# A change to a kernel

A Trainium2 kernel in raw Bass. Each change is traced through the code before it is run; then its result is given, and at the end why.

## The inputs

From the reference program:

~~~python
D_MODEL = 1024
BATCH = 1
SEQ = 512
DEPTH = 1
HEAD_DIM = 64
D_ATTN = D_MODEL // 2
D_RWKV = D_MODEL - D_ATTN
D_MIX = D_ATTN + D_RWKV
N_ATTN_HEADS = D_ATTN // HEAD_DIM
N_RWKV_HEADS = D_RWKV // HEAD_DIM
DILATED_BRANCHES = ((128, 1), (512, 4), (2048, 16))
Q_BLOCK = 128
LORA_DECAY = 32
LORA_AAA = 32
LORA_MV = 32
LORA_GATE = 96
D_FF = 4 * D_MODEL
NORM_EPS = 1e-6
GN_EPS = 64e-5
N_SHIFT = 3 * D_RWKV + LORA_DECAY + LORA_AAA + LORA_GATE
N_COLS_FIRST = 3 * D_ATTN + N_SHIFT
N_COLS_REST = N_COLS_FIRST + LORA_MV
N_ATTN_HEADS_2 = 8
ATTN_WIDTH = N_ATTN_HEADS_2 * HEAD_DIM
POOL_WIDTH = D_MODEL - ATTN_WIDTH
POOL_WINDOWS = (2, 4, 8, 16)
N_POOL_GROUPS = len(POOL_WINDOWS)
POOL_GROUP = POOL_WIDTH // N_POOL_GROUPS
IN_WIDTH = 3 * ATTN_WIDTH + POOL_WIDTH
MOBA_BLOCK = 256
MOBA_TOPK = 3
QUERY_CHUNK = 32
D_FF_2 = 4 * D_MODEL
EPS = 1e-6
_drawn_inputs = setup_inputs
def setup_inputs(seed=0):
    out = dict(first_inputs(seed))
    for name, value in second_inputs(seed + 1).items():
        if name != "x":
            out[name + "_2"] = value
    return out
def setup_inputs(seed=0):
    import zlib
    import numpy as np
    out = dict(_drawn_inputs(seed))
    spreads = {}
    factors = {'decay_up': 4.921,
     'aaa_a0': 3.62,
     'gn_w': 3.133,
     'gn_b': 8.0,
     'norm_mix_2': 7.107,
     'pool_scale_2': 21.851,
     'norm_mlp_2': 19.055,
     'norm_final_2': 7.401}
    for name, (base, spread) in spreads.items():
        noise = np.random.default_rng([zlib.crc32(name.encode()), seed]).standard_normal(out[name].shape)
        drawn = base * np.exp(spread * noise) if base else spread * noise
        out[name] = __import__('jax').numpy.asarray(drawn.astype(out[name].dtype))
    for name, factor in factors.items():
        out[name] = (out[name] * factor).astype(out[name].dtype)
    return out
~~~

## The kernel

This version passes the check below. Parts that the changes do not touch are left out, as marked.

~~~python
from contextlib import ExitStack
import numpy as np
import concourse.bass as bass
from concourse import mybir
F32 = mybir.dt.float32
F32R = mybir.dt.float32r
I32 = mybir.dt.int32
ALU = mybir.AluOpType
ACT = mybir.ActivationFunctionType
AX = mybir.AxisListType.X
P = 128
S = 512
TT = S // P
D = 1024
KT = D // P
# ... lines 16 to 21 left out
KH = KT // 2
CH = 64
NB = S // P
GW = 256
# ... lines 26 to 45 left out
def program(nc, a, out):
    with ExitStack() as ctx:
# ... lines 48 to 71 left out
        w_raw = sb("w_raw", [P, 2, KT, GW])
        w_hi = sb("w_hi", [P, 2, KT, GW], F32R)
        w_lo = sb("w_lo", [P, 2, KT, GW], F32R)
# ... lines 75 to 94 left out
        with ExitStack() as s:
            r = held(s)
            h_hi = r("h_hi", [P, KT, S], F32R)
            h_lo = r("h_lo", [P, KT, S], F32R)
# ... lines 99 to 226 left out
        ps = ctx.enter_context(nc.psum_tensor("ps", [P, 8, S], F32))
        kap, rkv = krkv[:, 0:HP, :], krkv[:, HP:4 * HP, :]
        rk, vy = rkv[:, 0:2 * HP, :], rkv[:, 2 * HP:3 * HP, :]
        kr = krkv[:, 0:2 * HP, :].rearrange("q (a p) t -> q p a t", a=2)
        names = (
# ... lines 232 to 238 stand in the diff
            "v_turned", "v_ready", "kap_turned", "kap_ready", "kt_turned", "kt_ready", "bt_turned", "bt_ready",
            "gv_done", "gv_ready", "r0_ready", "t_ready", "m_ready", "q_done", "q_ready", "dt_done",
            "r_turned", "r_final", "wu_done", "wu_ready", "f_done", "f_ready", "yt_done", "yt_ready", "grown", "x_done", "s_ready",
            "y_local", "y_done", "yc_ready", "ysq_ready", "var_ready", "yrs_ready", "yn_ready", "yn_turned", "y_scaled", "y_ready",
            "bias_built", "p_scaled", "s_done", "max_ready", "p_ready", "p_turned", "pt_ready",
            "pv_done", "o1_ready", "o_sd", "o_scaled", "o_turned", "mix_f32", "window_ready", "pooled",
            "wb_hi", "wb_lo", "half_hi", "half_lo", "d_hi", "s_sum", "u_ready", "c_added", "a_ready", "t_sum", "t_pool", "t_hi", "t_lo",
# ... lines 246 to 248 left out
        sm = {n: sem(n) for n in names}
        w_in = [sem("w_in_even"), sem("w_in_odd")]
# ... lines 251 to 270 left out
        PREP_IN = (G_RKV + 3, G_RKV + 5, G_QK1 + 1, G_QK1 + 3)
        N_MIX1, N_FFN1, N_MIX2, N_FFN2 = range(4)
        S_MIX1, S_FFN1, S_MIX2, S_FFN2, S_FINAL = 0, 4, 12, 20, 24
        Q_FFN1, Q_MIX2, Q_FFN2, Q_FINAL = 0, 12, 24, 32
# ... lines 275 to 283 stand in the diff
            return (T_FFN1, T_FFN2)[b] + 20 * q + 2 * u
        def square_at(b, q, u):
            return 32 * b + 8 * q + 2 * u
        def done(g):
            return (2 * g + 5 * sum(group(b, q, u) < g for b in range(2) for q in range(4) for u in seven(q))
# ... lines 289 to 294 stand in the diff
        def blocks(w, u, n, count=1):
# ... lines 296 to 302 stand in the diff
        def pair_at(b, q):
            return 3 * b + q
        def square_slot(u, j):
            return (squares_odd if u % 2 else hsq)[:, j, :]
        def down_block(w, n):
            at_ = {A11: 4, A12: 6, SUM2: 0, SUM1: 2, SUM3: 4, SUM4: 6, A22: 0}[n] * S
            return w[:, at_:at_ + 2 * S].rearrange("q (k n) -> q k n", n=GW)
        def down_raw(b, q, part):
            j, k = divmod(part, 2)
            return w_raw[:, group(b, q, 6 + j) % 2, k::2, :]
        def down_at(b, q, n):
            return 5 * pair_at(b, q) + (A11, SUM2, SUM1, SUM3, SUM4).index(n) + 1
# ... lines 315 to 330 left out
        def landed(g):
            twice = (G_IN2 + n for n, (kind, p) in enumerate(IN2) if kind == "qk")
            return 16 * (g // 2 + 1 + sum(t <= g and t % 2 == g % 2 for t in twice))
# ... lines 334 to 345 left out
        def _(sp):
            def load(g, src, i=None, per=0, n=GW):
                if not (i is None and g < 2):
                    sp.wait_ge(sm["w_lo_ready"], at(g - 1, i, per))
                sp.dma_start(w_raw[:, g % 2, :, 0:n], src.rearrange("(k p) n -> p k n", p=P))\
                    .then_inc(w_in[g % 2], 16)
            def load_x(c):
                sp.dma_start(xn[:, c, :], a["x"][0, rows(c), :]).then_inc(x_in[c], 16)
            def load_gain(dst, src):
                sp.dma_start(dst, src.broadcast_to([P, D])).then_inc(sm["gain_loaded"], 16)
            w1 = a["w_in_first"]
            sp.dma_start(gpre[0:1, :], a["norm_mix_pre"][0:1, :]).then_inc(sm["row_loaded"], 16)
# ... lines 358 to 362 left out
            for name, (row, n) in PAGE.items():
# ... lines 364 to 370 left out
                sp.dma_start(page[row:row + n, :], src).then_inc(sm["page_loaded"], 16)
# ... lines 372 to 374 left out
            for m, src, row in ((0, "decay_up", 0), (1, "aaa_up", 32), (2, "gate_up", 32)):
                lines = a[src].shape[1]
                sp.wait_ge(sm["consts_built"], 2)
                sp.dma_start(lora_up[row:row + lines, m, :], a[src][0]).then_inc(sm["lora_loaded"], 16)
# ... lines 379 to 385 left out
            def load_ffn(b, up, down, gains):
                for q in range(4):
                    g = group(b, q, 0)
                    for u in range(4):
                        if q and u > 1:
                            sp.wait_ge(sm["s_sum"], 4 * seventh(b, q, u - 2) + 4)
                        if u == 0 and q and paired(q - 1):
                            sp.wait_ge(sm["d_sum"], 4 * pair_at(b, q))
                        load(g + u, up[:, q * D + u * GW:q * D + (u + 1) * GW])
                        if b == 0 and (q, u) == (0, 2):
                            for c in range(TT):
                                sp.wait_ge(sm["x_rows_ready"], c + 1)
                                sp.dma_start(out[0, rows(c), :], xn[:, c, :]).then_inc(sm["x_kept"], 16)
                        if b == 0 and (q, u) == (3, 2):
                            sp.wait_ge(sm["mm_done"], done(g))
# ... lines 401 to 407 stand in the diff
                            gains()
            load(G_OUT1, a["w_out"][0][:, 0:GW])
            sp.wait_ge(sm["o_turned"], HP)
            for c in range(1, 3):
                load(G_OUT1 + c, a["w_out"][0][:, cols_of(c)])
            sp.wait_ge(sm["wu_done"], NB)
# ... lines 414 to 416 left out
            sp.wait_ge(sm["y_ready"], NB)
            for t in range(TT):
                load_x(t)
            def gains_mix2():
                sp.wait_ge(sm["squared"], 4 + 2 * HT)
                load_gain(gpost, a["norm_ffn_post"][0:1, :])
                load_gain(gpre, a["norm_mix_2"][0:1, :])
            def gain_final():
                sp.wait_ge(sm["squared"], 4 + 4 * HT)
# ... lines 426 to 430 left out
            for n, (kind, p) in enumerate(IN2):
# ... lines 432 to 434 left out
                else:
                    sp.wait_ge(sm["w_lo_ready"], g - 1)
                    for k in range(2):
                        columns = slice(k * 512 + p * P, k * 512 + (p + 1) * P)
                        sp.dma_start(w_raw[:, g % 2, :, k * P:(k + 1) * P], w2[:, columns].rearrange("(k q) n -> q k n", q=P))\
                            .then_inc(w_in[g % 2], 16)
            for n in range(4):
                g, half, columns = G_OUT2 + n, (n + 1) % 2, slice(n // 2 * 512, n // 2 * 512 + 512)
                sp.wait_ge(sm["w_lo_ready"], g - 1)
                sp.dma_start(wide(w_raw, g), a["w_out_2"][0][half * 512:(half + 1) * 512, columns].rearrange("(k q) n -> q k n", q=P))\
                    .then_inc(w_in[g % 2], 16)
            sp.wait_ge(sm["p_turned"], 8 * H)
            load_gain(gpre, a["norm_mlp_2"][0:1, :])
            load_ffn(1, a["w_up_2"][0], a["w_down_2"][0], gain_final)
            for c in range(TT):
                sp.wait_ge(sm["out_ready"], c + 1)
                if c + 1 < TT:
                    sp.dma_start(out[0, rows(c), :], xn[:, c, :]).then_inc(sm["stored"], 16)
            sp.dma_start(out[0, rows(TT - 1), S:D], xn[:, TT - 1, S:D]).then_inc(sm["stored"], 16)
            sp.wait_ge(sm["last_rows"], 1)
            sp.dma_start(out[0, rows(TT - 1), 0:S], xn[:, TT - 1, 0:S]).then_inc(sm["stored"], 16)
            sp.wait_ge(sm["stored"], 16 * (TT + 1))
        @blk.tensor
        def _(pe):
            mm = nc.tensor.matmul
            def product(g, tile, banks, hb, hi, lo, first=True, last=True, i=None, per=0, tper=0, between=None,
                        lower=None, third=None):
                if third is not None:
                    pe.wait_ge(sm["third_lo"], third)
                else:
                    pe.wait_ge(sm["w_lo_ready"], at(g + 1, i, per))
                for j in range(2):
                    if third is not None and j:
                        pe.wait_ge(sm["w_lo_ready"], g + 1)
                    if first and not (i is None and tile + j < 4):
                        pe.wait_ge(sm["tile_evacuated"], at(tile + j - 3, i, tper))
                    o = ps[:, banks[j], :]
                    for k in range(KT):
                        if lower is not None and j == 0:
                            pe.wait_ge(sm["hlo_ready"], lower + k + 1)
                        whi = w_hi[:, g % 2, k, j * P:(j + 1) * P]
                        wlo = w_lo[:, g % 2, k, j * P:(j + 1) * P]
                        mm(o, whi, hi[:, hb + k, :], start=first and k == 0, stop=False)
                        mm(o, whi, lo[:, hb + k, :], start=False, stop=False)
                        m = mm(o, wlo, hi[:, hb + k, :], start=False, stop=last and k == KT - 1)
                    m.then_inc(sm["mm_done"], 1)
                    if between is not None and j == 0:
                        between()
# ... lines 483 to 488 left out
            def product_natural(g, tile, then):
                for c in range(2):
                    pe.wait_ge(sm["w_lo_ready"], g + c + 1)
                    for b in range(2):
                        t = tile + 2 * c + b
                        pe.wait_ge(sm["tile_evacuated"], t - 3)
                        for q in range(2):
                            o = ps[:, t % 4, q * GW:(q + 1) * GW]
                            tok = slice((2 * b + q) * P, (2 * b + q + 1) * P)
                            for k in range(KT):
                                whi, wlo = w_hi[:, (g + c) % 2, k, :], w_lo[:, (g + c) % 2, k, :]
# ... lines 500 to 504 left out
            def row_product(o, tok, g, hb, hi, lo, first, last, own=True, ks=range(KT)):
                for k in ks:
                    whi, wlo = w_hi[:, g % 2, k, :], w_lo[:, g % 2, k, :]
# ... lines 508 to 515 left out
                        pe.wait_ge(sm["tile_evacuated"], at(tile + b - 3, i, tper))
# ... lines 517 to 529 left out
            def last_pair(n, g, tile, part):
                for c, late in ((0, 0), (1, 0), (0, 1), (1, 1), (2, 0), (3, 0), (2, 1), (3, 1)):
                    if c == 0:
                        pe.wait_ge(sm["w_lo_ready"], g + late + 1)
                    if not late:
                        pe.wait_ge(sm["tile_evacuated"], tile + c - 3)
# ... lines 536 to 544 left out
            def half_tokens(n, o, w, half):
                for k in range(KT):
                    if k % 4 == 0:
                        pe.wait_ge(sm["hlo_ready"], H_NORM[n] + 4 * half + 3 + k // 4)
                    tok = slice(2 * half * P, 2 * (half + 1) * P)
                    whi, wlo = w(w_hi, k), w(w_lo, k)
# ... lines 551 to 554 left out
            def first_tiles(n, g, tile):
                for half in range(2):
                    for c in range(2):
                        for j in range(2):
                            t = tile + 2 * c + j
                            if half == 0:
                                if j:
                                    pe.wait_ge(sm["w_lo_ready"], g + c + 1)
                                else:
                                    pe.wait_ge(sm["half_lo"], 2 * n + c - 1)
                                pe.wait_ge(sm["tile_evacuated"], t - 3)
# ... lines 566 to 572 left out
            def seven_products(b, q, u):
                g, tile, n = group(b, q, u), tile_at(b, q, u), seventh(b, q, u)
                low, high = slice(0, 2 * P), slice(2 * P, 4 * P)
                rhs = ((h_hi[:, 0:KH, low], h_lo[:, 0:KH, low]), (h_hi[:, KH:KT, low], h_lo[:, KH:KT, low]),
                       (th[:, 1, :, :], tl[:, 1, :, :]), (th[:, 0, :, :], tl[:, 0, :, :]), (th[:, 2, :, :], tl[:, 2, :, :]),
                       (h_hi[:, KH:KT, high], h_lo[:, KH:KT, high]), (th[:, 3, :, :], tl[:, 3, :, :]))
                def one(x, r, begin):
                    hi, lo = rhs[x]
                    o = region(b, q, u, r)
                    for k in range(KH):
                        whi, wlo = blocks(block_hi, u, x)[:, k, :], blocks(block_lo, u, x)[:, k, :]
                        mm(o, whi, hi[:, k, :], start=begin and k == 0, stop=False, skip_group_check=True)
                        mm(o, whi, lo[:, k, :], start=False, stop=False, skip_group_check=True)
# ... lines 586 to 598 stand in the diff
                pe.wait_ge(sm["wb_lo"], block_at(b, q, u, SUM1))
                if u == 0:
                    pe.wait_ge(sm["tile_evacuated"], tile - 1)
                one(SUM1, 2, True)
                pe.wait_ge(sm["w_lo_ready"], g + 1)
                pe.wait_ge(sm["u_ready"], 3 * n + 2)
                one(SUM3, 0, False)
                pe.wait_ge(sm["wb_lo"], block_at(b, q, u, SUM4))
                if u == 0:
                    pe.wait_ge(sm["tile_evacuated"], tile)
                one(SUM4, 3, True)
                pe.wait_ge(sm["wb_lo"], block_at(b, q, u, A22))
                pe.wait_ge(sm["u_ready"], 3 * n + 3)
                one(A22, 0, False)
            def seven_down(b, q):
# ... lines 614 to 617 left out
                def one(x, r, begin):
                    o, whi, wlo = ps[:, 4 + r, :], down_block(block_hi, x), down_block(block_lo, x)
# ... lines 620 to 635 left out
                pe.wait_ge(sm["db_lo"], down_at(b, q, A11))
                one(A11, 0, True)
                pe.wait_ge(sm["w_lo_ready"], g + 1)
                one(A12, 1, True)
                pe.wait_ge(sm["db_lo"], down_at(b, q, SUM2))
                pe.wait_ge(sm["dt_lower"], 4 * pair_at(b, q) + 4)
                pe.wait_ge(sm["tile_evacuated"], tile + 1)
                one(SUM2, 0, False)
                pe.wait_ge(sm["db_lo"], down_at(b, q, SUM1))
                one(SUM1, 2, True)
                pe.wait_ge(sm["db_lo"], down_at(b, q, SUM3))
                pe.wait_ge(sm["tile_evacuated"], tile + 3)
                one(SUM3, 0, False)
                pe.wait_ge(sm["db_lo"], down_at(b, q, SUM4))
                pe.wait_ge(sm["tile_evacuated"], tile + 4)
                one(SUM4, 2, False)
# ... lines 652 to 665 stand in the diff
                    pe.wait_ge(sm["w_lo_ready"], g + 1)
                    for ks in (range(0, 6), range(6, 8)):
                        pe.wait_ge(sm["squared"], squares + ks[-1] + 1)
                        for c in range(TT):
                            if c % 2 == 0 and ks[0] == 0:
                                pe.wait_ge(sm["tile_evacuated"], tile + c // 2 - 3)
# ... lines 672 to 699 left out
            pe.wait_ge(sm["w_lo_ready"], 1)
# ... lines 701 to 988 left out
            pe.wait_ge(sm["tile_evacuated"], T_OUT1)
# ... lines 990 to 1029 left out
                    pe.wait_ge(sm["tile_evacuated"], T_IN2 + 2 * IN2.index(("qk", p)) + 2)
# ... lines 1031 to 1043 left out
                    pe.wait_ge(sm["tile_evacuated"], T_IN2 + 2 * IN2.index(("v", p // 2)) + 2)
# ... lines 1045 to 1069 left out
            def channels(n, base):
                g, tile = G_IN2 + n, T_IN2 + 2 * n
                pe.wait_ge(sm["w_lo_ready"], g + 1)
                for j in range(2):
                    pe.wait_ge(sm["tile_evacuated"], tile + j - 3)
                    o = ps[:, (tile + j) % 4, :]
                    for k in range(KT):
                        whi, wlo = (w[:, g % 2, k, j * P:(j + 1) * P] for w in (w_hi, w_lo))
# ... lines 1078 to 1089 left out
                        pe.wait_ge(sm["tile_evacuated"], tile + c // 2 - 3)
# ... lines 1091 to 1097 left out
            def mixed_step(o, c, g, hi, lo, k, first, last):
                whi, wlo = wide(w_hi, g)[:, k, :], wide(w_lo, g)[:, k, :]
# ... lines 1100 to 1122 left out
                    pe.wait_ge(sm["tile_evacuated"], T_OUT2 + c - 3)
# ... lines 1124 to 1148 left out
        def _(act):
            af = nc.scalar.activation
            def split(g, i=None, per=0, n=GW):
                act.wait_ge(w_in[g % 2], at(landed(g), i, 8 * per))
                if not (i is None and g < 2):
                    act.wait_ge(sm["mm_done"], at(done(g - 1), i, 2 * per))
                af(w_hi[:, g % 2, :, 0:n], w_raw[:, g % 2, :, 0:n], ACT.Copy).then_inc(sm["w_hi_ready"], 1)
            def evacuate(g, j, tile, dst, i=None, per=0, func=ACT.Copy, scale=1.0, bank=None):
                act.wait_ge(sm["mm_done"], at(done(g) + j + 1, i, 2 * per))
                af(dst, ps[:, tile % 4 if bank is None else bank, :], func, scale=scale).then_inc(sm["tile_evacuated"], 1)
# ... lines 1159 to 1172 left out
            def upper(n, c):
                for b in range(2):
                    act.wait_ge(sm["rows_turned"], 8 * n + 2 * c + b + 1)
                    af(h_hi[:, 4 * b:4 * b + 4, rows(c)], by_k(ps[:, 4 + 2 * (c % 2) + b, :]), ACT.Copy).then_inc(sm["hhi_ready"], 1)
            roots = [0]
            def split_half(g, j, first="half_hi"):
                columns = slice(j * P, (j + 1) * P)
                af(w_hi[:, g % 2, :, columns], w_raw[:, g % 2, :, columns], ACT.Copy)\
                    .then_inc(sm["w_hi_ready" if j else first], 1)
            def norm_pair(n, g, last, twice):
# ... lines 1183 to 1190 left out
                act.wait_ge(w_in[g % 2], landed(g))
# ... lines 1192 to 1200 left out
                act.wait_ge(w_in[(g + 1) % 2], landed(g + 1))
                act.wait_ge(sm["mm_done"], done(g))
                split_half(g + 1, 0)
                if twice:
                    second_root(n, 2)
                    second_root(n, 3)
                split_half(g + 1, 1)
# ... lines 1208 to 1214 stand in the diff
                act.wait_ge(w_in[g % 2], landed(g))
                block_upper(b, q, u, A11, w_raw[:, g % 2, :, 0:P], 2).then_inc(sm["wb_hi"], 1)
            def upper_sum(b, q, u, n):
                act.wait_ge(sm["s_sum"], 4 * seventh(b, q, u) + {SUM1: 1, SUM2: 2, SUM3: 3, SUM4: 4}[n])
                src = {SUM1: S1, SUM2: S2, SUM3: raw(group(b, q, u), 2), SUM4: S4}[n]
                block_upper(b, q, u, n, src).then_inc(sm["w_hi_ready" if n == SUM3 else "wb_hi"], 1)
            def upper_a22(b, q, u):
                g = group(b, q, u)
                act.wait_ge(w_in[g % 2], landed(g))
                block_upper(b, q, u, A22, raw(g, 3)).then_inc(sm["wb_hi"], 1)
            def copied(b, q, u, step):
                at_, (product, j, n) = square_at(b, q, u), ((A11, 0, 0), (SUM2, 0, 1), (SUM3, 1, 1))[step]
                act.wait_ge(sm["mm_done"], done(group(b, q, u)) + product + 1)
                act.wait_ge(sm["squared"], at_ + j + 1)
                af(half_slot(b, q, u, j, n), region(b, q, u, 0), ACT.Copy).then_inc(sm["u_ready"], 1)
            def rest(b, q, u):
                act.wait_ge(sm["mm_done"], done(group(b, q, u)) + A22 + 1)
                af(half_slot(b, q, u, 1, 0), region(b, q, u, 0), ACT.Relu)
            def positive(b, q, u, j):
                if j == 0:
                    act.wait_ge(sm["c_added"], 4 * seventh(b, q, u) + 4)
                    o = tmp[:, 2 * (u % 2), :]
                else:
                    o = half_slot(b, q, u, 1, 1)
                af(o, o, ACT.Relu).then_inc(sm["tile_evacuated"], 1)
            def square_high(b, q, u, j):
                act.drain()
                af(a_hi[:, 2 * u + j, :], tmp[:, 2 * (u % 2) + j, :], ACT.Square).then_inc(sm["a_ready"], 1)
                act.wait_ge(sm["squared"], square_at(b, q, u) + j + 1)
                summed = 12 * b + max(0, min(4 * q + u - 1, 12))
                if summed:
                    act.wait_ge(sm["dt_sum"], summed)
                af(square_slot(u, j), tmp[:, 2 * (u % 2) + j, :], ACT.Square).then_inc(sm["square_f32"], 1)
            def upper_down(b, q, n):
                g, at_ = group(b, q, 6), done(group(b, q, 6))
                if n in (A11, A12):
                    act.wait_ge(w_in[g % 2], landed(g))
                    act.wait_ge(sm["mm_done"], done(g - 1))
                else:
                    act.wait_ge(sm["mm_done"], at_ + {SUM2: 0, SUM1: 0, SUM3: A11 + 1, SUM4: A12 + 1, A22: SUM2 + 1}[n])
                    if n != A22:
                        act.wait_ge(sm["d_sum"], 4 * pair_at(b, q) + {SUM1: 1, SUM2: 2, SUM3: 3, SUM4: 4}[n])
                src = {A11: down_raw(b, q, 0), A12: down_raw(b, q, 1), SUM1: D1[:, :, :], SUM2: D2[:, :, :], SUM3: down_raw(b, q, 2),
                       SUM4: D4[:, :, :], A22: down_raw(b, q, 3)}[n]
                af(down_block(block_hi, n), src, ACT.Copy).then_inc(sm["w_hi_ready" if n in (A12, A22) else "db_hi"], 1)
            def upper_down_t(b, q, n):
                act.wait_ge(sm["dt_sum"], 4 * pair_at(b, q) + 4)
                af(down_upper_t(n), dt_f32[b][:, n], ACT.Copy).then_inc(sm["dt_upper"], 1)
            def first_up(b, u, j):
                act.wait_ge(sm["squared"], square_at(b, 0, u) + j + 1)
                evacuate(group(b, 0, u), j, tile_at(b, 0, u) + j, tmp[:, 2 * (u % 2) + j, :], func=ACT.Relu)
            def upper_t(b, n):
                src, count = ((tf1[:, 1], 3), (tf1[:, 0], 2), (tf2[:, 0], 1), (tf2[:, 1], 2))[n]
                if n < 2:
                    act.wait_ge(sm["t_sum"], 3 * b + count)
                else:
                    act.wait_ge(sm["t_pool"], 2 * b + count)
                af(th[:, (1, 0, 2, 3)[n]], src, ACT.Copy).then_inc(sm["t_hi"], 1)
            def down_upper(g, half):
                act.wait_ge(w_in[g % 2], landed(g))
                act.wait_ge(sm["mm_done"], done(g - 1) + 2 * half + 2)
                k = slice(KH * half, KH * (half + 1))
                m = af(w_hi[:, g % 2, k, :], w_raw[:, g % 2, k, :], ACT.Copy)
                m.then_inc(sm["w_hi_ready" if half else "d_hi"], 1)
            def up(b, q, u):
# ... lines 1280 to 1295 stand in the diff
                    copied(b, q, u, 2)
                    return
                if u == 0:
                    upper_sum(b, q, u, SUM4)
                    upper_a22(b, q, u + 1)
                upper_a(b, q, u + 1)
                copied(b, q, u, 1)
                upper_sum(b, q, u + 1, SUM2)
                if u:
                    positive(b, q, u - 1, 0)
                upper_sum(b, q, u + 1, SUM1)
                if u:
                    positive(b, q, u - 1, 1)
                copied(b, q, u, 2)
                if u:
                    square_high(b, q, u - 1, 0)
                upper_sum(b, q, u + 1, SUM3)
                upper_sum(b, q, u + 1, SUM4)
# ... lines 1314 to 1346 stand in the diff
                    if paired(q):
                        for t in (1, 0, 2, 3):
                            upper_down_t(b, q, t)
                        for x in (A11, A12, SUM2, SUM1, SUM3, SUM4, A22):
                            upper_down(b, q, x)
                        upper_a(b, q + 1, 0)
                        upper_sum(b, q + 1, 0, SUM2)
                        upper_sum(b, q + 1, 0, SUM1)
                        continue
                    for c in range(2):
                        split(g + c + 2)
                        for j in range(2):
                            act.wait_ge(sm["tile_evacuated"], tile + 2 * c + j + 1)
# ... lines 1360 to 1383 left out
            af(par[:, 0:PAGE_ROWS], ps[:, 3, 0:PAGE_ROWS], ACT.Copy).then_inc(sm["par_ready"], 1)
            for j in range(2):
                act.wait_ge(sm["mm_done"], j + 1)
                act.wait_ge(sm["consts_built"], 2)
                af(zraw[:, j, 1:S + 1], ps[:, j, :], ACT.Copy).then_inc(sm["tile_evacuated"], 1)
            act.wait_ge(sm["lora_loaded"], 48)
            af(up_hi[:, :, :], lora_up[:, :, :], ACT.Copy).then_inc(sm["lora_hi"], 1)
            split(G_RKV + 1)
            act.wait_ge(sm["shifted"], 2)
# ... lines 1393 to 1395 left out
            af(xl_hi[:, 0, :], xwa[:, :], ACT.Copy).then_inc(sm["lora_hi"], 1)
            af(xl_hi[:, 1, :], xag[:, :], ACT.Copy).then_inc(sm["lora_hi"], 1)
            def lora(p):
# ... lines 1399 to 1401 left out
                af(gT[:, p, :], ps[:, 6, :], ACT.Copy).then_inc(sm["lora_evacuated"], 1)
# ... lines 1403 to 1421 left out
                    act.wait_ge(sm["shifted"], tile - 1)
# ... lines 1423 to 1549 left out
                            .then_inc(sm["tile_evacuated"], 1)
# ... lines 1551 to 1615 left out
                        .then_inc(sm["tile_evacuated"], 1)
# ... lines 1617 to 1659 left out
                act.wait_ge(sm["tile_evacuated"], tile + c + 1)
# ... lines 1661 to 1669 left out
            act.wait_ge(sm["tile_evacuated"], T_OUT2 + 4)
# ... lines 1671 to 1674 left out
                act.wait_ge(sm["tile_evacuated"], T_OUT2 + 4 + c + 1)
# ... lines 1676 to 1679 left out
                act.wait_ge(sm["tile_evacuated"], tile + c + 1)
# ... lines 1681 to 1687 left out
            act.wait_ge(sm["tile_evacuated"], tile + TT)
# ... lines 1689 to 1694 left out
        def _(dve):
            v = nc.vector
            def split(g, i=None, per=0, n=GW):
                dve.wait_ge(sm["w_hi_ready"], at(g + 1, i, per))
                v.tensor_tensor(w_lo[:, g % 2, :, 0:n], w_raw[:, g % 2, :, 0:n], w_hi[:, g % 2, :, 0:n].bitcast(F32),
                                ALU.subtract).then_inc(sm["w_lo_ready"], 1)
            def lower(h, k, src):
                dve.wait_ge(sm["hhi_ready"], h + k + 1)
                v.tensor_tensor(h_lo[:, k, :], src, h_hi[:, k, :].bitcast(F32), ALU.subtract).then_inc(sm["hlo_ready"], 1)
# ... lines 1704 to 1725 left out
            def lower_rest(g):
                dve.wait_ge(sm["w_hi_ready"], g + 1)
                dve.wait_ge(sm["w_lo_ready"], g)
                columns = slice(P, 2 * P)
                v.tensor_tensor(w_lo[:, g % 2, :, columns], w_raw[:, g % 2, :, columns], w_hi[:, g % 2, :, columns].bitcast(F32),
                                ALU.subtract).then_inc(sm["w_lo_ready"], 1)
# ... lines 1732 to 1779 left out
            def block_lower(u, n, src, count=1):
                return v.tensor_tensor(blocks(block_lo, u, n, count), src, blocks(block_hi, u, n, count).bitcast(F32), ALU.subtract)
            def lower_block(b, q, u, n):
                g = group(b, q, u)
                src = {A11: w_raw[:, g % 2, :, 0:P], SUM1: S1, SUM2: S2, SUM3: raw(g, 2), SUM4: S4, A22: raw(g, 3)}[n]
                if n == SUM3:
                    dve.wait_ge(sm["w_hi_ready"], g + 1)
                    block_lower(u, n, src).then_inc(sm["w_lo_ready"], 1)
                else:
                    dve.wait_ge(sm["wb_hi"], block_at(b, q, u, n))
                    block_lower(u, n, src, 2 if n == A11 else 1).then_inc(sm["wb_lo"], 1)
            def down_lower(b, q, half):
                g = group(b, q, 4)
# ... lines 1793 to 1799 stand in the diff
                    m.then_inc(sm["w_lo_ready"], 1)
            def added(b, q, u, step):
                n, j, half, r = ((A12, 0, 0, 1), (SUM1, 0, 1, 2), (SUM3, 1, 1, 2), (SUM4, 0, 1, 3))[step]
                dve.wait_ge(sm["mm_done"], done(group(b, q, u)) + n + 1)
# ... lines 1804 to 1809 left out
            def square_low(b, q, u, j):
                at_ = square_at(b, q, u) + j
                dve.wait_ge(sm["a_ready"], at_ + 1)
                dve.wait_ge(sm["square_f32"], at_ + 1)
                v.tensor_tensor(a_lo[:, 2 * u + j, :], square_slot(u, j), a_hi[:, 2 * u + j, :].bitcast(F32), ALU.subtract)\
                    .then_inc(sm["squared"], 1)
            def sums_t():
# ... lines 1817 to 1821 left out
                m.then_inc(sm["t_sum"], 1)
# ... lines 1823 to 1825 left out
                v.tensor_tensor(tf1[:, 0], tf1[:, 0], h_lo[:, 0:KH, 0:2 * P].bitcast(F32), ALU.subtract).then_inc(sm["t_sum"], 1)
# ... lines 1827 to 1829 left out
                m.then_inc(sm["t_sum"], 1)
            def lower_t(b, n):
                src, at_ = ((tf1[:, 1], 1), (tf1[:, 0], 0), (tf2[:, 0], 2), (tf2[:, 1], 3))[n]
                dve.wait_ge(sm["t_hi"], 4 * b + n + 1)
                v.tensor_tensor(tl[:, at_], src, th[:, at_].bitcast(F32), ALU.subtract).then_inc(sm["t_lo"], 1)
# ... lines 1835 to 1865 left out
            def lower_down(b, q, n):
# ... lines 1867 to 1873 left out
                v.tensor_tensor(down_block(block_lo, n), src, down_block(block_hi, n).bitcast(F32), ALU.subtract)\
                    .then_inc(sm["w_lo_ready" if n in (A12, A22) else "db_lo"], 1)
            def sum_down(b, q, n):
                g = group(b, q, 6)
                if n == SUM1:
                    dve.wait_ge(w_in[g % 2], landed(g))
                    dve.wait_ge(w_in[(g + 1) % 2], landed(g + 1))
# ... lines 1881 to 1891 left out
            def add_product(b, q, x, r, half, j, first=False, count=1):
                dve.wait_ge(sm["mm_done"], done(group(b, q, 6)) + x + 1)
# ... lines 1894 to 1898 left out
                m.then_inc(sm["tile_evacuated"], count)
            def seven_down(b, q, before_last, before_end):
# ... lines 1901 to 1915 left out
                add_product(b, q, SUM4, 2, 1, 0)
                add_product(b, q, A22, 0, 0, 1, first=True, count=2)
            def add_rows(b, q, tile, g, j, columns):
                dve.wait_ge(sm["mm_done"], done(g) + j + 1)
                o, x = (yw, xn)[b][:, 2 * j:2 * j + 2, columns], two(ps[:, (tile + j) % 4, :])
                if b + q:
                    m = v.tensor_tensor(o, o, x, ALU.add)
                else:
                    m = v.tensor_copy(o, x)
# ... lines 1925 to 1951 stand in the diff
                    if paired(q):
                        lower_down_t(b, q, 1)
                        lower_down_t(b, q, 0)
                        add_rows(b, q, tile, g, 0, cols_of(0))
# ... lines 1956 to 1958 left out
                        lower_down(b, q, A11)
                        lower_down(b, q, A12)
                        sum_down(b, q, SUM1)
# ... lines 1962 to 2057 left out
                dve.wait_ge(sm["tile_evacuated"], tile + 1)
# ... lines 2059 to 2061 left out
                dve.wait_ge(sm["tile_evacuated"], j + 1)
# ... lines 2063 to 2262 left out
                v.tensor_tensor(h_lo[:, p, :], src, h_hi[:, p, :].bitcast(F32), ALU.subtract).then_inc(sm["hlo_ready"], 1)
# ... lines 2264 to 2275 left out
                dve.wait_ge(sm["tile_evacuated"], T_U2 + g + 1)
# ... lines 2277 to 2296 left out
                    .then_inc(sm["tile_evacuated"], 1)
# ... lines 2298 to 2305 left out
                    .then_inc(sm["tile_evacuated"], 1)
# ... lines 2307 to 2317 left out
                    .then_inc(sm["tile_evacuated"], 1)
# ... lines 2319 to 2345 left out
                v.tensor_tensor(o, o, ps[:, (T_OUT2 + c) % 4, :], ALU.add).then_inc(sm["tile_evacuated"], 1)
# ... lines 2347 to 2353 left out
                v.tensor_tensor(o, o, ps[:, (T_OUT2 + 4 + c) % 4, :], ALU.add).then_inc(sm["tile_evacuated"], 1)
# ... lines 2355 to 2357 left out
            def last_sum(c, columns, bank=None):
                o = xn[:, c, columns]
                return v.tensor_tensor(o, o, ps[:, (tile + c) % 4 if bank is None else bank, columns.start - 2 * GW:columns.stop - 2 * GW], ALU.add)
# ... lines 2361 to 2365 left out
                last_sum(c, slice(2 * GW, 4 * GW)).then_inc(sm["tile_evacuated"], 1)
# ... lines 2367 to 2371 left out
            last_sum(2, slice(2 * GW, 4 * GW)).then_inc(sm["tile_evacuated"], 1)
# ... lines 2373 to 2378 left out
            last_sum(c, slice(3 * GW, 4 * GW), 4).then_inc(sm["tile_evacuated"], 1)
# ... lines 2380 to 2386 left out
        def _(pool):
# ... lines 2388 to 2517 left out
            def sums_s(b, q, u):
                g, n = group(b, q, u), seventh(b, q, u)
                pool.wait_ge(w_in[g % 2], landed(g))
                if n:
                    pool.wait_ge(sm["wb_lo"], block_at(*before(b, q, u), SUM1))
                if u == 0 and paired(q - 1):
                    pool.wait_ge(sm["db_lo"], down_at(b, q - 1, SUM1))
                g_.tensor_tensor(S1, raw(g, 2), raw(g, 3), ALU.add).then_inc(sm["s_sum"], 1)
                pool.drain()
                g_.tensor_tensor(S2, S1, raw(g, 0), ALU.subtract).then_inc(sm["s_sum"], 1)
                g_.tensor_tensor(raw(g, 2), raw(g, 0), raw(g, 2), ALU.subtract).then_inc(sm["s_sum"], 1)
            def last_sum(b, q, u):
                g, n = group(b, q, u), seventh(b, q, u)
                if n:
                    pool.wait_ge(sm["wb_lo"], block_at(*before(b, q, u), SUM4))
# ... lines 2533 to 2541 stand in the diff
                pool.wait_ge(sm["square_f32"], square_at(b, q, u) + 2)
                low, high = slice(0, 2 * P), slice(2 * P, 4 * P)
                t1, t2, t3, t4 = (dt_f32[b][:, n, u, :] for n in range(4))
                x, y = square_slot(u, 0), square_slot(u, 1)
# ... lines 2546 to 2551 left out
            def ffn(b, n):
                pool.wait_ge(sm["t_sum"], 3 * b + 1)
                t3, t4 = tf2[:, 0], tf2[:, 1]
                g_.tensor_tensor(t3, t3, h_lo[:, 0:KH, 2 * P:4 * P].bitcast(F32), ALU.subtract).then_inc(sm["t_pool"], 1)
                pool.wait_ge(sm["t_sum"], 3 * b + 3)
# ... lines 2557 to 2562 stand in the diff
                    sums_s(b, q, 0)
                    last_sum(b, q, 0)
                    sums_s(b, q, 1)
                    for u in range(4):
                        if u < 3:
                            last_sum(b, q, u + 1)
                        if u < 2:
                            sums_s(b, q, u + 2)
# ... lines 2571 to 2574 left out
            def other_half(n, g):
                pool.wait_ge(sm["w_hi_ready"], g + 1)
                pool.wait_ge(sm["half_lo"], 2 * n - 1)
                columns = slice(P, 2 * P)
                g_.tensor_tensor(w_lo[:, g % 2, :, columns], w_raw[:, g % 2, :, columns],
                                 w_hi[:, g % 2, :, columns].bitcast(F32), ALU.subtract).then_inc(sm["w_lo_ready"], 1)
            pool.nop().then_inc(sm["squared"], 4)
# ... lines 2582 to 2591 left out
            pool.wait_ge(sm["tile_evacuated"], T_U2 + 1)
# ... lines 2593 to 2622 left out
~~~

## The check

Each version is built for the chip and then run in the instruction-level simulator with its race detector on. The run must end, and the outputs must be finite and agree with the reference within bounds. A version can fail by a data race, a semaphore race, a deadlock, NaN or inf, wrong values, a read of memory that it has not written, or a refusal by the build. The simulator fills memory that was never written with NaN and refuses most reads of bytes that still belong to an earlier tile.

## Change 1, to the kernel above

~~~diff
--- before.py
+++ after.py
@@ -232,7 +232,7 @@
             "consts_built", "eps_built", "row_loaded", "gain_spread", "page_loaded", "page_turned", "par_ready", "lora_loaded", "wpool_loaded",
             "gain_loaded", "part_squared", "pre_ready", "sd_ready", "x_rows_ready", "hn_ready", "rows_turned", "slot_free",
             "yg_ready", "hhi_ready", "third_hi", "third_lo",
-            "hlo_ready", "w_hi_ready", "w_lo_ready", "mm_done", "tile_evacuated", "shifted", "squared", "square_f32",
+            "hlo_ready", "third_half", "w_hi_ready", "w_lo_ready", "mm_done", "tile_evacuated", "shifted", "squared", "square_f32",
             "lora_act", "lora_hi", "lora_lo", "lora_mm", "lora_evacuated", "kk_sq", "kk_ss", "kk_norm",
             "cum_ready", "lx_ready", "decays_ready", "kk_ready", "prep_pool",
             "bonus_in", "bonus_sum", "prep_done", "gates_folded", "scaled", "la_done", "la_masked", "ka_done", "ka_masked",
@@ -275,9 +275,9 @@
         H_MIX1, H_OUT1, H_FFN1, H_MIX2, H_OUT2, H_FFN2 = (8 * n for n in range(6))
         A11, A12, SUM2, SUM1, SUM3, SUM4, A22 = range(7)
         def seven(q):
-            return range(4 if q else 0)
+            return range(4) if q else range(3, 4)
         def seventh(b, q, u):
-            return 12 * b + 4 * (q - 1) + u
+            return 13 * b + 4 * q + u - 3
         def group(b, q, u):
             return (G_FFN1, G_FFN2)[b] + 8 * q + u
         def tile_at(b, q, u):
@@ -289,6 +289,8 @@
                     + 3 * sum(group(b, q, 7) < g for b in range(2) for q in range(3)))
         def block_free(b, q, u, n):
             g = group(b, q, u)
+            if q == 0:
+                return done(g - 1 if n in (SUM3, SUM4, A22) else g)
             if u == 0:
                 return done(g - 2) + {A11: SUM3, A12: SUM3, SUM2: SUM4, SUM1: SUM4, SUM3: A22, SUM4: A22, A22: SUM1}[n] + 1
             return done(g - 1) + (0 if n == A22 else n + 1)
@@ -296,7 +298,7 @@
             at_ = (n + (u % 2 if n == A22 else 0) + 4) % 8 * S
             return by_rows(w[:, at_:at_ + count * S])
         def block_at(b, q, u, n):
-            order = (A11, SUM2, SUM1, A22, SUM4) if u == 0 else (A22, A11, SUM2, SUM1, SUM4)
+            order = (A11, SUM2, SUM1, A22, SUM4) if u == 0 else (A22, A11, SUM2, SUM1, SUM4) if q else (A22, SUM4, A11, SUM2, SUM1)
             return 5 * seventh(b, q, u) + order.index(n) + 1
         def paired(q):
             return q < 3
@@ -401,7 +403,7 @@
                             for c in range(TT):
                                 sp.dma_start(xn[:, c, :], out[0, rows(c), :]).then_inc(sm["x_back"], 16)
                     for c in range(4):
-                        if q and c < 2:
+                        if c + 2 in seven(q) and c < 2:
                             sp.wait_ge(sm["s_sum"], 4 * seventh(b, q, c + 2) + 4)
                         load(g + 4 + c, down[q * D:(q + 1) * D, cols_of(c)])
                         if (q, c) == (3, 1):
@@ -586,13 +588,15 @@
                         m = mm(o, wlo, hi[:, k, :], start=False, stop=k == KH - 1, skip_group_check=True)
                     m.then_inc(sm["mm_done"], 1)
                 pe.wait_ge(sm["tile_evacuated"], tile - 3)
+                if q == 0:
+                    pe.wait_ge(sm["t_sum"], 3 * b + 3)
                 pe.wait_ge(sm["wb_lo"], block_at(b, q, u, A11))
                 one(A11, 0, True)
                 if u == 0:
                     pe.wait_ge(sm["tile_evacuated"], tile - 2)
                 one(A12, 1, True)
                 pe.wait_ge(sm["wb_lo"], block_at(b, q, u, SUM2))
-                if (q, u) == (1, 0):
+                if q == 0:
                     pe.wait_ge(sm["t_lo"], 4 * b + 4)
                 pe.wait_ge(sm["u_ready"], 3 * n + 1)
                 one(SUM2, 0, False)
@@ -652,14 +656,31 @@
                 pe.wait_ge(sm["w_lo_ready"], g + 2)
                 pe.wait_ge(sm["tile_evacuated"], tile + 5)
                 one(A22, 0, False)
+            def third_group(b):
+                g, tile = group(b, 0, 2), tile_at(b, 0, 2)
+                for half in range(2):
+                    if half:
+                        pe.wait_ge(sm["w_lo_ready"], g + 1)
+                    else:
+                        pe.wait_ge(sm["third_lo"], b + 1)
+                    for j in range(2):
+                        if half == 0:
+                            pe.wait_ge(sm["tile_evacuated"], tile + j - 3)
+                        o = ps[:, (tile + j) % 4, :]
+                        for k in range(KH * half, KH * (half + 1)):
+                            whi, wlo = (w[:, g % 2, k, j * P:(j + 1) * P] for w in (w_hi, w_lo))
+                            mm(o, whi, h_hi[:, k, :], start=k == 0, stop=False)
+                            mm(o, whi, h_lo[:, k, :], start=False, stop=False)
+                            m = mm(o, wlo, h_hi[:, k, :], start=False, stop=k == KT - 1)
+                        if half:
+                            m.then_inc(sm["mm_done"], 1)
+                        elif j:
+                            m.then_inc(sm["third_half"], 1)
             def ffn(b, n, after_norm):
                 for q in range(4):
                     if q == 0:
                         first_tiles(n, group(b, 0, 0), tile_at(b, 0, 0))
-                        for u in (2, 3):
-                            t = tile_at(b, 0, u)
-                            product(group(b, 0, u), t, [(t + j) % 4 for j in range(2)], 0, h_hi, h_lo,
-                                    third=b + 1 if u == 2 else None)
+                        third_group(b)
                     for u in seven(q):
                         seven_products(b, q, u)
                     g, tile, squares = group(b, q, 4), tile_at(b, q, 4), 4 + square_at(b, q, 0)
@@ -1208,7 +1229,10 @@
                 upper(n, 2)
                 upper(n, 3)
             def block_upper(b, q, u, n, src, count=1):
-                act.wait_ge(sm["mm_done"], block_free(b, q, u, n + count - 1))
+                if q == 0 and n == A11:
+                    act.wait_ge(sm["third_half"], b + 1)
+                else:
+                    act.wait_ge(sm["mm_done"], block_free(b, q, u, n + count - 1))
                 return af(blocks(block_hi, u, n, count), src, ACT.Copy)
             def upper_a(b, q, u):
                 g = group(b, q, u)
@@ -1280,16 +1304,22 @@
                 if u == 0:
                     upper_a22(b, q, u)
                     upper_sum(b, q, u, SUM3)
-                else:
+                elif q:
                     rest(b, q, u - 1)
                     if u < 3:
                         upper_a22(b, q, u + 1)
                 copied(b, q, u, 0)
                 if u == 3:
-                    positive(b, q, 2, 0)
-                    positive(b, q, 2, 1)
+                    if q:
+                        positive(b, q, 2, 0)
+                        positive(b, q, 2, 1)
+                    else:
+                        first_up(b, 2, 0)
+                        first_up(b, 2, 1)
                     down_upper(group(b, q, 4), 0)
                     copied(b, q, u, 1)
+                    if q == 0:
+                        act.wait_ge(sm["t_lo"], 4 * b + 4)
                     square_high(b, q, 2, 0)
                     square_high(b, q, 2, 1)
                     down_upper(group(b, q, 4), 1)
@@ -1314,33 +1344,36 @@
                 if u:
                     square_high(b, q, u - 1, 1)
             def ffn(b):
-                for u in range(4):
-                    if u == 1:
-                        g = group(b, 0, 2)
-                        act.wait_ge(w_in[g % 2], landed(g))
-                        act.wait_ge(sm["mm_done"], done(g - 1))
-                        split_half(g, 0, "third_hi")
-                        split_half(g, 1)
-                    elif u:
-                        split(group(b, 0, u + 1))
-                    for j in range(2):
-                        first_up(b, u, j)
-                        if u == 1:
-                            upper_t(b, j)
-                        if u == 2:
-                            upper_t(b, 2 + j)
-                            if j:
-                                act.wait_ge(sm["t_lo"], 4 * b + 4)
-                        if u or j:
-                            square_high(b, 0, u - 1 + j, 1 - j)
+                for j in range(2):
+                    first_up(b, 0, j)
+                square_high(b, 0, 0, 0)
+                g = group(b, 0, 2)
+                act.wait_ge(w_in[g % 2], landed(g))
+                act.wait_ge(sm["mm_done"], done(g - 1))
+                for half in range(2):
+                    k = slice(KH * half, KH * (half + 1))
+                    m = af(w_hi[:, g % 2, k, :], w_raw[:, g % 2, k, :], ACT.Copy)
+                    m.then_inc(sm["w_hi_ready" if half else "third_hi"], 1)
+                for j in range(2):
+                    first_up(b, 1, j)
+                    upper_t(b, j)
+                    square_high(b, 0, j, 1 - j)
+                upper_t(b, 2)
+                upper_t(b, 3)
+                square_high(b, 0, 1, 1)
+                upper_a22(b, 0, 3)
+                upper_sum(b, 0, 3, SUM3)
+                upper_sum(b, 0, 3, SUM4)
+                upper_a(b, 0, 3)
+                upper_sum(b, 0, 3, SUM2)
+                upper_sum(b, 0, 3, SUM1)
                 for q in range(4):
                     for u in seven(q):
                         up(b, q, u)
-                    if q:
-                        rest(b, q, 3)
-                        positive(b, q, 3, 0)
-                        positive(b, q, 3, 1)
-                        square_high(b, q, 3, 0)
+                    rest(b, q, 3)
+                    positive(b, q, 3, 0)
+                    positive(b, q, 3, 1)
+                    square_high(b, q, 3, 0)
                     square_high(b, q, 3, 1)
                     g, tile = group(b, q, 4), tile_at(b, q, 4)
                     split(g + 1)
@@ -1793,7 +1826,7 @@
                 if half:
                     dve.wait_ge(sm["w_hi_ready"], g + 1)
                 else:
-                    dve.wait_ge(sm["d_hi"], 3 * b + q)
+                    dve.wait_ge(sm["d_hi"], 4 * b + q + 1)
                 k = slice(KH * half, KH * (half + 1))
                 m = v.tensor_tensor(w_lo[:, g % 2, k, :], w_raw[:, g % 2, k, :], w_hi[:, g % 2, k, :].bitcast(F32), ALU.subtract)
                 if half:
@@ -1925,27 +1958,29 @@
                 m.then_inc(sm["tile_evacuated"], 1)
             def ffn(b):
                 sums_t()
-                for u in range(4):
-                    if u == 1:
-                        g = group(b, 0, 2)
+                square_low(b, 0, 0, 0)
+                g = group(b, 0, 2)
+                for half in range(2):
+                    if half:
+                        dve.wait_ge(sm["w_hi_ready"], g + 1)
+                        dve.wait_ge(sm["w_lo_ready"], g)
+                    else:
                         dve.wait_ge(sm["third_hi"], b + 1)
-                        v.tensor_tensor(w_lo[:, g % 2, :, 0:P], w_raw[:, g % 2, :, 0:P], w_hi[:, g % 2, :, 0:P].bitcast(F32),
-                                        ALU.subtract).then_inc(sm["third_lo"], 1)
-                        lower_rest(g)
-                    elif u:
-                        split(group(b, 0, u + 1))
-                    for j in range(2):
-                        if u == 1:
-                            lower_t(b, j)
-                        if u == 2:
-                            lower_t(b, 2 + j)
-                        if u or j:
-                            square_low(b, 0, u - 1 + j, 1 - j)
+                    k = slice(KH * half, KH * (half + 1))
+                    m = v.tensor_tensor(w_lo[:, g % 2, k, :], w_raw[:, g % 2, k, :], w_hi[:, g % 2, k, :].bitcast(F32), ALU.subtract)
+                    m.then_inc(sm["w_lo_ready" if half else "third_lo"], 1)
+                for j in range(2):
+                    lower_t(b, j)
+                    square_low(b, 0, j, 1 - j)
+                lower_t(b, 2)
+                lower_t(b, 3)
+                square_low(b, 0, 1, 1)
+                for n in (A22, SUM3, SUM4, A11, SUM2, SUM1):
+                    lower_block(b, 0, 3, n)
                 for q in range(4):
                     for u in seven(q):
                         up(b, q, u)
-                    if q:
-                        square_low(b, q, 3, 0)
+                    square_low(b, q, 3, 0)
                     square_low(b, q, 3, 1)
                     g, tile = group(b, q, 4), tile_at(b, q, 4)
                     split(g + 1)
@@ -2533,9 +2568,9 @@
                 pool.drain()
                 g_.tensor_tensor(S4, raw(g, 1), S2, ALU.subtract).then_inc(sm["s_sum"], 1)
             def before(b, q, u):
-                if u:
-                    return b, q, u - 1
-                return (b, q - 1, 3) if q > 1 else (b - 1, 3, 3)
+                if q == 0:
+                    return b - 1, 3, 3
+                return (b, q, u - 1) if u else (b, q - 1, 3)
             def sums_dt(b, q, u):
                 if b + q + u == 0:
                     pool.wait_ge(sm["x_kept"], 16 * TT)
@@ -2557,6 +2592,8 @@
                 g_.tensor_tensor(t4, h_hi[:, KH:KT, 0:2 * P].bitcast(F32), tf1[:, 1], ALU.subtract)
                 pool.drain()
                 g_.tensor_tensor(t4, t4, h_lo[:, KH:KT, 0:2 * P].bitcast(F32), ALU.add).then_inc(sm["t_pool"], 1)
+                sums_s(b, 0, 3)
+                last_sum(b, 0, 3)
                 for u in range(4):
                     sums_dt(b, 0, u)
                 for q in range(1, 4):
~~~

### Trace

1. The diff, in order.
- A semaphore `third_half` is added.
- `seven(0)` becomes `range(3, 4)`, so group u=3 of q=0 takes the seven-product path; `seventh` becomes 13b+4q+u-3.
- `block_free` and `block_at` get q=0 cases, which set when blocks of w_hi/w_lo are free and the `wb_hi`/`wb_lo` numbering.
- SP: the `s_sum` wait before the down loads applies where `c + 2 in seven(q)`.
- PE: `seven_products` gets a `t_sum` wait and a `t_lo` wait at q=0. `third_group` computes group u=2 in two contraction halves.
- ACT: `block_upper` waits on `third_half` for A11 at q=0; `up` gets q=0 branches; `ffn` is reordered.
- DVE: `d_hi` is counted 4b+q+1; `ffn` is reordered, with the lowers of group 3 as A22, SUM3, SUM4, A11, SUM2, SUM1.
- Pool: `before` is rewritten; `sums_s(b,0,3)` and `last_sum(b,0,3)` are added.

2. Indices. `seventh`: (0,0,3)=0, (0,1,0)=1, (0,2,1)=6, (0,3,3)=12, (1,0,3)=13. These are consecutive. `done(g)` uses `seven(q)`, so group (b,0,3) now counts 2+5=7 increments of `mm_done`, matching seven calls of `one`. `third_group` increments `mm_done` only in half 1, twice. `before(b,0,3)` gives (b-1,3,3), ordinal 12 for b=1, and `if n:` skips it for b=0. The counts close.

3. Is `d_hi` consistent? ACT now calls `down_upper(group(b,q,4),0)` at u=3 of every q, four per b. DVE waits 4b+q+1: 1, 2, 3, 4, then 5 to 8. It closes.

4. Which block slots does group 3 use? `at_ = (n + (u % 2 if n == A22 else 0) + 4) % 8 * S`: A11 4, A12 5, SUM2 6, SUM1 7, SUM3 0, SUM4 1, A22 3. One parity of w_hi holds KT*GW=2048 elements, or four slots. `down_upper` half 0 waits for two products and half 1 for four, so group 4 overlays slots 4 to 7, parity 1. Hence groups 0, 2 and 4 are parity 1, and groups 1, 3 and 5 are parity 0. SUM3, SUM4 and A22 overlay group 1 and wait `done(g-1)`, all products before group 2: right. A11 and A12 overlay k 0..3 of group 2 and wait `third_half`, incremented after j=1 of half 0. TensorE matmuls complete in program order, so j=0 is covered. SUM2 and SUM1 wait `done(g)`, after group 2. The w_hi and w_lo reuse closes.

5. Can PE stick? A11 of u=3 needs `wb_lo` ordinal 3 in the order (A22, SUM4, A11, SUM2, SUM1). DVE makes A22, SUM3, SUM4, A11 in that order, with SUM3 going to `w_lo_ready`. ACT reaches `upper_a` after `third_half`, and SUM2 after `done(g)`, which PE gives once `third_group` ends. `third_group` half 1 needs `w_lo_ready` G+3 (G = group(b,0,0)), given by DVE's half 1 before the blocks. `copied(b,0,3,0)` needs `squared` 7 with 4 preset: squares (0,0), (0,1), (1,0), all earlier in the DVE list. No cycle appears in the printed lines.

6. PSUM: A11 of u=3 waits only `tile-3`, while u=2 is still in its two banks, since `first_up(b,2,j)` follows `copied(b,0,3,0)`. Does `region` share those banks? `region` is left out. The u=0 waits from tile-3 to tile, one per region, would fit four banks for even u and the other four for odd u, but that remains unseen. No fault is claimed here.

7. w_raw is the remaining buffer, and the lower order changed under it. Question: who frees w_raw parity 0, holding group 3, for group 5? SP runs `load(g + 4 + c, ...)` at c=1. `load` waits `sm["w_lo_ready"], at(g - 1, i, per)`, which with i None reads as the count G+4, matching the plain `g - 1` of the other loads. The line before it waits `s_sum` 4*seventh(b,0,3)+4, which is 4 for b=0. Then it writes all of `w_raw[:, g % 2, :, 0:n]`.

8. Who gives `w_lo_ready` its count G+4? Each group gives one: group 2 gives G+3 in its half 1. Group 3 gives it in `lower_block(..., SUM3)`: `block_lower(u, n, src).then_inc(sm["w_lo_ready"], 1)`. In the new DVE list SUM3 is second, right after A22. A11 is fourth, and reads `w_raw[:, g % 2, :, 0:P]`, the very slot.

9. For q≥1, ACT's `up` issues `upper_a`, SUM2, SUM1, SUM3, SUM4, and `block_at` lists A22, A11, SUM2, SUM1, SUM4. The DVE body of `up` is left out, but ACT's SUM3 follows `upper_a` there. At q=0 ACT instead runs `upper_a22`, SUM3, SUM4, then `upper_a(b, 0, 3)`, which reads `w_raw[:, g % 2, :, 0:P]` only after `third_half`. So neither ACT's read nor DVE's read of A11/A12 lies before the count that SP waits for.

10. Does another wait order them? `s_sum` 4 comes from Pool's `last_sum(b,0,3)`, which writes S4 from raw(g,1) and S2. It depends on the landed data and Pool's sums; for b=0 `n` is 0, so no `wb_lo` wait stands in it, and for b=1 it names the previous b's blocks. Neither mentions A11 of (b,0,3). SP's preceding load of group 4 waits G+3 only. The printed branch at (q,c)=(3,1) does not apply. `upper_a`'s wait on `w_in` only says that data landed; it does not hold back a later DMA. PE's use of `wb_lo` is not awaited by SP.

11. First trip, b=0: DVE finishes A22 and SUM3; `w_lo_ready` becomes G+4. Pool has `s_sum` 4. SP issues group 5's DMA into parity 0. ACT may still be at SUM4 or waiting for `third_half`; it then reads columns 0:P while the down weights arrive. DVE's A11 lower subtracts from the same bytes later. If the DMA lands first, A11 and A12 would be down weights, so wrong values could follow as well. The Trainium skill's "DMA: Bandwidth & Descriptors" leaves such ordering to semaphore waits before issue, and none is present.

12. Weighing: the counts, w_hi/w_lo reuse and `d_hi` close; the region banks stay unseen. The w_raw overwrite is unordered on every schedule, in both FFNs, and the race detector should meet it before any comparison of values. The forecast is a data race between the load of group 5 and the A11/A12 reads of group 3 by ACT and DVE.

Verdict before the run: it fails with a data race (chance of passing: 8 in 100).

### Result

The version failed with a data race.

~~~text
RaceCondition: Single-core race (core 0)
WRITE(w_raw) without proper synchronization with prior op READ(w_raw) which is Activation instruction #318, but this WRITE is only synchronized with Activation instructions through #316. The current op is SDMA packets on HWDGE queue of SP (qSPDynamicHW) engines 0,1,2,3,4,5,6,7,8,9,10,11,12,13,14,15 (#52 on engine 0).
Prior Instruction I-11750 : ACT Activation wait:S[third_half]>=1 out=[dt.float32r@w_hi_set+2048:[[4096, 128], [1, 1024]]] in=[dt.float32@w_raw_set:[[4096, 128], [256, 8], [1, 128]], 0, 1, 0] func=ActivationFunctionType.Copy  update:S[wb_hi]++1
Current Instruction I-153 :  SP DMACopy wait:S[w_lo_ready]>=21 out=[dt.float32@w_raw_set:[[4096, 128], [256, 8], [1, 256]]] in=[dt.float32@w_ffn_down_dram_set+256:[[1024, 128], [131072, 8], [1, 256]]] queue=qSPDynamicHW mode=Copy oob_is_err=True cce_op=AluOpType.bypass single_packet=False ant_dge_precooked=True  update:S[w_in_even]+=16
~~~

## Trying a fix

Step 11 of the trace found this fault. I-153 is group 5's load into `w_raw`, waiting `w_lo_ready` 21; I-11750 is `upper_a` after `third_half`, Activation #318, beyond the covered #316. SP must also await group 3's A11 `wb_lo`, after both engines' reads.

~~~diff
--- before.py
+++ after.py
@@ -406,4 +406,6 @@
                         if c + 2 in seven(q) and c < 2:
                             sp.wait_ge(sm["s_sum"], 4 * seventh(b, q, c + 2) + 4)
+                            if q == 0:
+                                sp.wait_ge(sm["wb_lo"], block_at(b, q, c + 2, A11))
                         load(g + 4 + c, down[q * D:(q + 1) * D, cols_of(c)])
                         if (q, c) == (3, 1):
~~~

At q=0 only c=1 enters the branch, so SP waits `wb_lo` 3, then 68. DVE's A11 increment follows its own `w_raw` read and, through `wb_hi`, ACT's; A22 and SUM3 come earlier. Making A11 needs groups up to 3, not group 5, so no deadlock cycle is visible. Later `wb_lo` increments follow the counted ones. The left-out region banks and overlays could still hide another fault, but a pass is likely. Chance of passing: 82 in 100.

The patched version passed the check.

The pass confirms that the `wb_lo` wait removes the race in the simulator; the patched version was not run on a chip. The patch cures the fault: the counted increment follows DVE's A11 read, which follows ACT's. It holds group 5's load back until those reads are done, and keeps the change. The forecast's doubt about left-out banks and overlays showed no fault in this run.

## Why change 1 failed

The deciding rule comes from code and message: the counts awaited before a slot is reloaded must together follow every read of the slot. In the passing kernel `split` gave group 3's count after the whole slot had been read by ACT and DVE. A chip is exposed too: the DMA page of the Trainium skill places semaphore waits on the issuing sequencer before dispatch, and none in the failing version covers the read.

The trace in hindsight. The trace's forecast was right, and by the real cause. Steps 8 to 10 decided it. Too broad as worded: step 6, "A11 of u=3 waits only `tile-3`", which holds of `tile_evacuated` alone; PE also waits there for `t_sum` at 3b+3 and for `wb_lo`, at 3 for b=0. False in part: step 9 gives `block_at`'s order A22, A11, SUM2, SUM1, SUM4 for all of q≥1, but at u=0 it is A11, SUM2, SUM1, A22, SUM4; the finding for q=0 does not rest on it. Step 6 rested on the left-out `region`, and step 9 left DVE's `up` unseen. The message confirms the ACT pair for b=0; the DVE pair and b=1 are not named. The pass of the patched version closes the doubt of step 6 for the simulator only.

To carry over. When a group's work is split into blocks and reordered, check that the semaphore counts awaited before its raw slot is reloaded, taken together, still come after the last block that reads the slot on each reading engine.
